# Conditioned mixing block, then two layers of recurrence, attention and feed-forward

A Trainium2 kernel in Tile, and a series of changes to it. Each change is traced through the code, then its result is given.

The activations are 1024 features by 512 tokens, held as eight [128, 512] `x` tiles. `w` streams weight chunks from DRAM through the four-buffer `ring` and splits each into F32R `hi` and `lo`; `mm3` accumulates three products into one PSUM bank, mostly one of the four of `pa`. Each layer's `mix` runs the gated recurrence `rnn` over eight columns, writes cumulative forget sums to `cdram`, runs eight heads of attention in two halves, and merges both branches, with `ffn` running outside it. TensorE multiplies and transposes, ScalarE evaluates functions and VectorE does elementwise work and scans. Tile generates the semaphores, gives a tile its slot at its first write, and reuses the slot only after every access to the earlier tile; `pin` keeps chosen instructions in program order.

## The inputs

The reference program's inputs, by name, type and shape:

~~~text
x: float32 [1, 512, 1024]
c: float32 [1, 1024]
mod_w: float32 [1, 1024, 6144]
mod_b: float32 [1, 6144]
norm1_g: float32 [1, 1024]
w_in: float32 [1, 1024, 7680]
gate_b: float32 [1, 3072]
conv_w: float32 [1, 31, 512]
conv_b: float32 [1, 512]
conv_ln_g: float32 [1, 512]
conv_ln_b: float32 [1, 512]
w_conv_proj: float32 [1, 512, 1024]
hgrn_lb: float32 [1, 512]
hgrn_norm_g: float32 [1, 128]
w_hgrn_proj: float32 [1, 512, 1024]
sb_qn_g: float32 [1, 64]
sb_kn_g: float32 [1, 64]
w_sb_proj: float32 [1, 512, 1024]
w_out: float32 [1, 1024, 1024]
norm2_g: float32 [1, 1024]
mlp_w1: float32 [1, 1024, 4096]
mlp_w2: float32 [1, 4096, 1024]
ffn1_norm_2: float32 [2, 1024]
ffn1_w_gate_2: float32 [2, 1024, 2816]
ffn1_w_up_2: float32 [2, 1024, 2816]
ffn1_w_down_2: float32 [2, 2816, 1024]
mix_norm_2: float32 [2, 1024]
w_in_2: float32 [2, 1024, 7176]
b_in_2: float32 [2, 7176]
q_norm_2: float32 [2, 128]
k_norm_2: float32 [2, 128]
conv_w_2: float32 [2, 4, 1024]
conv_b_2: float32 [2, 1024]
lru_w_a_2: float32 [2, 16, 64, 64]
lru_b_a_2: float32 [2, 1024]
lru_w_x_2: float32 [2, 16, 64, 64]
lru_b_x_2: float32 [2, 1024]
lru_lambda_2: float32 [2, 1024]
w_o_attn_2: float32 [2, 1024, 1024]
w_o_rnn_2: float32 [2, 1024, 1024]
w_out_2: float32 [2, 1024, 1024]
ffn2_norm_2: float32 [2, 1024]
ffn2_w_gate_2: float32 [2, 1024, 2816]
ffn2_w_up_2: float32 [2, 1024, 2816]
ffn2_w_down_2: float32 [2, 2816, 1024]
~~~

## The kernel

This version passes the check below. Parts that the changes do not touch are left out, as marked.

~~~python
from contextlib import ExitStack, nullcontext
import numpy as np
import concourse.bass as bass
import concourse.tile as tile
from concourse import mybir
F32 = mybir.dt.float32
F32R = mybir.dt.float32r
U8 = mybir.dt.uint8
AF = mybir.ActivationFunctionType
OP = mybir.AluOpType
AX = mybir.AxisListType
PSUM = bass.MemoryType.PSUM
DRAM = bass.MemoryType.DRAM
D, S, F1, F2 = 1024, 512, 4096, 2816
CW1, CW2 = 31, 4
EPS = 1e-6
NL = 2
MIX = 3080
MW = 1026
def _cols(name, l, kt, c0):
    return [(name, l, k, 2, c0, 256) for k in range(0, kt, 2)]
def _rows(name, l, kt, c0):
    return [(name, l, k, 1, c0, 512) for k in range(kt)]
# ... lines 24 to 47 left out
def _both(a, b):
    return [c for ab in zip(a, b) for c in ab]
BRANCHES = ((1, "w_hgrn_proj"), (0, "w_conv_proj"), (2, "w_sb_proj"))
def _plan_ffn(n, l):
    p = []
    for f in range(0, 22, 2):
        g = _cols(f"ffn{n}_w_gate_2", l, 8, f * 128)
        u = _cols(f"ffn{n}_w_up_2", l, 8, f * 128)
        p += _both(g, u)
    for m in range(0, 8, 2):
        p += _cols(f"ffn{n}_w_down_2", l, 22, m * 128)
    return p
# ... lines 60 to 89 left out
LAY, NVEC = _vec_layout()
RC, RS, RM = 3.0, 0.6, 0.4
class Build:
    def __init__(self, ctx, tc, ap):
        self.ctx, self.tc, self.nc, self.ap = ctx, tc, tc.nc, ap
        self.n = 0
        self.bg = {}
        self.tags = {}
        self.pool(ctx, "keep", x=8, h=16, y=1, p=1, sq=2, rb=2)
        self.ring = ctx.enter_context(tc.tile_pool(name="ring", bufs=4))
        self.cp = ctx.enter_context(tc.tile_pool(name="cp", bufs=1))
        self.sm = ctx.enter_context(tc.tile_pool(name="sm", bufs=1))
        self.pa = ctx.enter_context(tc.tile_pool(name="pa", bufs=4, space=PSUM))
        self.dp = ctx.enter_context(tc.tile_pool(name="dp", bufs=2, space=DRAM))
        self.tap = lambda *a: None
    def id(self, p):
        self.n += 1
        return f"{p}{self.n}"
    def pool(self, ctx, name, **tags):
        p = ctx.enter_context(self.tc.tile_pool(name=name, bufs=1))
        for tag, bufs in tags.items():
            self.tags[tag] = (p, bufs)
        return p
    def t(self, tag, dt=F32, shape=(128, 512)):
        p, bufs = self.tags[tag]
        return self.lined(p, shape, dt, tag=tag, bufs=bufs, name=self.id(tag))
    def lined(self, p, shape, dt=F32, **how):
        w, to = shape[-1], 64 if how.get("bufs", 1) % 2 else 32
        if len(shape) > 2 or w % to == 0:
            return p.tile(list(shape), dt, **how)
        return p.tile([shape[0], -(-w // to) * to], dt, **how)[:, :w]
    def small(self, w, g="m", bufs=4):
        return self.lined(self.sm, (128, w), tag=f"{g}{w}", bufs=bufs, name=self.id("m"))
    def acc(self):
        return self.pa.tile([128, 512], F32, tag="a", name=self.id("a"))
    def banks(self, ctx, **tags):
        self.px = ctx.enter_context(self.tc.tile_pool(name=self.id("px"), bufs=1, space=PSUM))
        self.pxt = tags
    def aux(self, tag="xm"):
        tag = tag if tag in self.pxt else "xh"
        return self.px.tile([128, 512], F32, tag=tag, bufs=self.pxt[tag], name=self.id(tag))
    def col(self, name, i=0, n=1):
        o, c = LAY[name]
        assert i + n <= c
        return self.cv[:, o + i:o + i + n]
    def hp(self):
        return self.tc.high_priority()
    def stream(self, name, plan):
        self.wap, self.plan, self.pos, self.off = self.ap[name], plan, 0, 0
    def w(self, *key, ordered=False):
# ... lines 140 to 145 left out
        with self.hp():
            raw = self.ring.tile([128, kt, nco], F32, tag="raw", name=self.id("raw"))
            src = self.wap[self.off:self.off + 128 * n].rearrange("(p k n) -> p k n", p=128, k=kt)
            load = nc.sync.dma_start(raw, src)
            if ordered:
                self.pin(load)
            hi = self.ring.tile([128, kt, nco], F32R, tag="hi", name=self.id("hi"))
            lo = self.ring.tile([128, kt, nco], F32R, tag="lo", name=self.id("lo"))
            nc.scalar.copy(hi, raw)
            nc.vector.tensor_tensor(lo, raw, hi.bitcast(F32), op=OP.subtract)
        self.off += 128 * n
        self.behind()
        return hi, lo
    def later(self, stream, pieces, rate):
        self.bg.setdefault(stream, [0.0, rate, []])
        self.bg[stream][1] = rate
        self.bg[stream][2] += pieces
    def behind(self, everything=False):
        for st in self.bg.values():
            st[0] = st[0] + st[1] if st[2] else 0.0
            while st[2] and (everything or st[0] >= 1.0):
                st[0] -= 1.0
                st[2].pop(0)()
    def pin(self, ins):
        self.tc.keep_in_program_order(ins)
        return ins
    def split(self, src, tag, shape=(128, 512)):
        hi, lo = self.t(tag, F32R, shape), self.t(tag, F32R, shape)
        self.nc.scalar.copy(hi, src)
        self.nc.vector.tensor_tensor(lo, src, hi.bitcast(F32), op=OP.subtract)
        return hi, lo
    def mm3(self, acc, w, x, start, stop):
        mm = self.nc.tensor.matmul
        mm(acc, w[0], x[0], start=start, stop=False)
        mm(acc, w[0], x[1], start=False, stop=False)
        mm(acc, w[1], x[0], start=False, stop=stop)
    def cols(self, accs, chunk, first, last, x):
        hi, lo = self.w(*chunk)
        k0, kt = chunk[2], chunk[3]
        for m, a in enumerate(accs):
            c = slice(m * 128, m * 128 + 128)
            for kk in range(kt):
                k = k0 + kk
                self.mm3(a, (hi[:, kk, c], lo[:, kk, c]), x[k - first], k == first, k == last)
    def pair(self, name, l, kt, c0, x):
        accs = [self.acc(), self.acc()]
        for ch in _cols(name, l, kt, c0):
            self.cols(accs, ch, 0, kt - 1, x)
        return accs
    def pairs(self, c0, c1, x):
        accs = [self.acc() for _ in range(4)]
        for a, b in zip(c0, c1):
            self.cols(accs[0:2], a, 0, len(c0) * 2 - 1, x)
            self.cols(accs[2:4], b, 0, len(c0) * 2 - 1, x)
        return accs
    def tokens(self, name, l, c0, h):
        accs = [self.acc() for _ in range(4)]
        for ch in _rows(name, l, 8, c0):
            hi, lo = self.w(*ch)
            for tt, a in enumerate(accs):
                ts = slice(tt * 128, tt * 128 + 128)
                k = ch[2]
                x = h[k]
                self.mm3(a, (x[0][:, ts], x[1][:, ts]), (hi[:, 0], lo[:, 0]), k == 0, k == 7)
        return accs
    def rows_of(self, p, scale, xt="xm"):
        ps = self.aux(xt)
        for i in range(4):
            self.nc.tensor.matmul(ps[:, i:i + 1], p[:, i * 128:i * 128 + 128], self.ones[scale][:, 0:1],
                                  start=True, stop=True)
        return ps[:, 0:4]
    def rows_of_sum(self, parts, scale, xt):
        ps = self.aux(xt)
        for n, p in enumerate(parts):
            for i in range(4):
                self.nc.tensor.matmul(ps[:, i:i + 1], p[:, i * 128:i * 128 + 128], self.ones[scale][:, 0:1],
                                      start=n == i == 0, stop=n == len(parts) - 1, skip_group_check=True)
        return ps[:, 0:4]
    def rsqrt(self, src, w, g="m"):
        nc = self.nc
        m, r = self.small(w, g), self.small(w, g)
        nc.vector.tensor_scalar(m, src, EPS, None, op0=OP.add)
        nc.gpsimd.tensor_tensor(r, m, self.mhalf[:, :w], op=OP.pow)
        return r
    def spread(self, rt, xt="xm", tr="rb", out=True):
        nc = self.nc
        ps = self.aux(xt)
        for i in range(4):
            nc.tensor.transpose(ps[:, i * 128:i * 128 + 128], rt[:, i:i + 1].to_broadcast([128, 128]), self.ident)
        if not out:
            return ps
        rb = self.t(tr)
        nc.scalar.copy(rb, ps)
        return rb
    def stats(self):
        rt = self.rsqrt(self.rows_of(self.p, 1.0 / D), 4)
        return rt, self.spread(rt)
    def square(self, x, tag="sq"):
        t = self.t(tag)
        self.nc.scalar.activation(t, x, AF.Square)
        return t
    def add_square(self, x, first):
        if first:
            self.p = self.square(x, "p")
        else:
            q = self.square(x)
            self.nc.vector.tensor_tensor(self.p, self.p, q, op=OP.add)
    def setup(self):
# ... lines 254 to 261 left out
        for v, nm in ((1.0, "one"), (1.0 / D, "oned"), (1.0 / 512, "onec"), (1.0 / 128, "onev")):
            o = self.lined(cp, (128, 128 if v in (1.0, 1.0 / 512) else 2), name=nm)
            nc.gpsimd.memset(o, v)
            self.ones[v] = o
# ... lines 266 to 268 left out
    def mod_dot(self, raw, i, out):
        return self.nc.vector.scalar_tensor_tensor(raw[:, i], raw[:, i], 0.5, self.cs, op0=OP.mult, op1=OP.mult,
                                                   accum_out=out)
    def mod_first(self, j):
        nc = self.nc
        sh, sc = self.mod[:, j:j + 1], self.mod[:, 8 + j:9 + j]
        with self.hp():
            raw = self.t("mq", shape=(128, 2, 1088))[:, :, 0:MW]
            self.pin(nc.sync.dma_start(raw, self.ap["mod_a"][j]))
            for i, o in ((1, sc), (0, sh)):
                self.pin(self.mod_dot(raw, i, o))
            nc.vector.tensor_tensor(sc, sc, self.col("norm1_g", j), op=OP.mult)
    def mod_rest(self, j, tag="mr"):
        nc = self.nc
        raw = self.t(tag, shape=(128, 1, 1088))[:, :, 0:MW]
        nc.sync.dma_start(raw, self.ap["mod_b_"][j])
        g, o = j // 4, 16 + j // 4 * 4
# ... lines 286 to 293 left out
    def warm(self, n):
        one = self.ones[1.0]
        ps = self.aux("xh")
        for _ in range(n):
            self.pin(self.nc.tensor.matmul(ps, one, one[:, None, :].to_broadcast([128, 4, 128]), start=True, stop=True))
    def heads_T(self, *a):
        with self.hp():
            return self.heads_T_(*a)
    def heads_T_(self, src, nh, dh, gain, banks=("xm", "xm")):
        nc = self.nc
        ms, m, r = [self.small(4 * nh) for _ in range(3)]
        for tt in range(4):
            sq = self.square(src[tt], "t")
            nc.vector.tensor_reduce(ms[:, tt * nh:tt * nh + nh], sq.rearrange("p (h d) -> p h d", d=dh),
                                    op=OP.add, axis=AX.X)
        nc.vector.tensor_scalar(m, ms, 1.0 / dh, EPS, op0=OP.mult, op1=OP.add)
        nc.gpsimd.tensor_tensor(r, m, self.mhalf[:, :4 * nh], op=OP.pow)
        for tt in range(4):
            y = src[tt].rearrange("p (h d) -> p h d", d=dh)
            rr = r[:, tt * nh:tt * nh + nh][:, :, None].to_broadcast([128, nh, dh])
            nc.vector.tensor_tensor(y, y, rr, op=OP.mult)
        out = []
        for j in range(4):
            ps = self.aux(banks[j % 2] if "xm" in self.pxt else "xs")
            for tt in range(4):
                nc.tensor.transpose(ps[:, tt * 128:tt * 128 + 128], src[tt][:, j * 128:j * 128 + 128], self.ident)
            o = self.t("qkT")
            nc.scalar.activation(o, ps, AF.Copy, scale=gain)
            out.append(o)
        return out
    def hgrn_levels(self, heads):
        nc = self.nc
        mm = nc.tensor.matmul
        grp = lambda a: a.rearrange("p (g t) -> p g t", g=4)
        st, res = [], []
# ... lines 329 to 333 left out
        for n, (q, k) in enumerate(heads):
            ST = self.t("ST")
# ... lines 336 to 377 left out
        return res
    def hgrn_out(self, v, hd, ST, so1, so2):
        nc = self.nc
        mm = nc.tensor.matmul
# ... lines 382 to 394 left out
    def sb_part(self, qT, kT, v, hd, ii, out):
# ... lines 396 to 412 left out
        P = self.t("P", shape=(128, 514))
# ... lines 414 to 430 left out
    def conv(self, up, ys, j, tap):
        nc = self.nc
        wv = self.col("conv_w", j * CW1 + tap)
        src = up[j][:, tap:tap + 512]
        if tap == 0:
            nc.scalar.activation(ys[j], src, AF.Identity, scale=wv, bias=self.col("conv_b", j))
        else:
            self.pin(nc.vector.scalar_tensor_tensor(ys[j], src, wv, ys[j], op0=OP.mult, op1=OP.add))
# ... lines 439 to 459 left out
    def silu2(self, a, tag):
        nc = self.nc
        y = self.t(tag)
        with self.hp():
            nc.scalar.activation(y, a, AF.Tanh, scale=0.5)
            nc.vector.scalar_tensor_tensor(y, y, 1.0, a, op0=OP.add, op1=OP.mult)
        return y
    def load_x(self, src):
        self.x = [self.t("x") for _ in range(8)]
        for i in range(8):
            self.nc.gpsimd.dma_start(self.x[i], src(i))
    def first_block(self):
        nc = self.nc
        src = lambda i: self.ap["xT"][i * 128:i * 128 + 128, :]
        with ExitStack() as ctx:
            fp = ctx.enter_context(self.tc.tile_pool(name="fp", bufs=1))
# ... lines 476 to 525 left out
    def first_mix(self, ctx, fp, src):
# ... lines 527 to 584 left out
        self.lvl = fp.tile([128, 8, 128], U8, name="lvl")
# ... lines 586 to 624 left out
        for c in (0, 256):
            sg = []
            for a in self.pair("w_in", 0, 8, 512 + c, h):
                s = self.t("t")
                with self.hp():
                    nc.scalar.activation(s, a, AF.Tanh, scale=0.5)
                sg.append(s)
            for i, a in enumerate(self.pair("w_in", 0, 8, c, h)):
                u = self.t("up", shape=(128, 512 + CW1 - 1))
                nc.gpsimd.memset(u[:, :CW1 - 1], 0.0)
                with self.hp():
                    nc.vector.scalar_tensor_tensor(u[:, CW1 - 1:], sg[i], 1.0, a, op0=OP.add, op1=OP.mult)
                up.append(u)
            self.later("conv", [lambda j=j, tap=tap: self.conv(up, cy, j, tap) for tap in range(CW1)
                                for j in range(len(up) - 2, len(up))], RC)
        self.later("conv", [lambda: self.conv_norm(cy)], RC)
        for n, c in enumerate((3072, 3584, 4096)):
            ts = []
            for a in self.tokens("w_in", 0, c, h):
                v = self.t(("qe", "fk", "v")[n])
                with self.hp():
                    nc.scalar.copy(v, a)
                ts.append(v)
            if n == 0:
                sc8 = self.lined(fp, (128, 1), name="sc8")
                nc.vector.tensor_scalar(sc8, self.col("sb_qn_g"), 0.125, None, op0=OP.mult)
                qT = self.heads_T(ts, 8, 64, sc8)
            elif n == 1:
                kT = self.heads_T(ts, 8, 64, self.col("sb_kn_g"))
            else:
                v = ts
        so = [self.t("sbo") for _ in range(4)]
        self.later("sb", [lambda hd=hd, ii=ii: self.sb_part(qT, kT, v, hd, ii, so[hd // 2])
                          for hd in range(8) for ii in ((0, 1), (2,), (3,))], RS)
        self.later("mod", [lambda j=j: self.mod_rest(j) for j in range(24)], RM)
        ys = {1: []}
        for c in (2560, 2816):
            for a in self.pair("w_in", 0, 8, c, h):
                g = self.silu2(a, "t")
                with self.hp():
                    nc.vector.tensor_tensor(g, g, on[len(ys[1])], op=OP.mult)
                    ys[1].append(self.split(g, "Y"))
        mg = [None] * 8
        for n, (b, wn) in enumerate(BRANCHES):
            if n == 2:
                self.behind(True)
            if n:
                with self.hp():
                    ys[b] = [self.split(s, "Y") for s in (cy if b == 0 else so)]
            for m in range(0, 8, 2):
                ga = self.pair("w_in", 0, 8, 4608 + b * 1024 + m * 128, h)
                ya = self.pair(wn, 0, 4, m * 128, ys[b])
                for i in range(2):
                    if n:
                        y = self.t("t")
                    elif m < 4:
                        y = self.t("x")
                    else:
                        y = self.t("up", shape=(128, 512 + CW1 - 1))[:, :512]
                    with self.hp():
                        bi = b * 8 + m + i
                        nc.scalar.activation(y, ga[i], AF.Tanh, scale=0.5, bias=self.col("gate_b", bi))
                        nc.vector.scalar_tensor_tensor(y, y, 1.0, ya[i], op0=OP.add, op1=OP.mult)
                        if n:
                            g = mg[m + i]
                            nc.vector.tensor_tensor(g, g, y, op=OP.add)
                        else:
                            mg[m + i] = y
        for nm, b in (("yc", 0), ("yh", 1), ("ys", 2)):
# ... lines 694 to 696 left out
    def ready(self, i, norm, spill=None):
        if i == 0:
            self.hx = []
        x = self.x[i]
        self.add_square(x, i == 0)
        y = self.t("y")
        self.nc.vector.tensor_scalar(y, x, self.col(norm, i), None, op0=OP.mult)
        self.hx.append(self.split(y, "h"))
        if spill is not None:
            self.nc.gpsimd.dma_start(spill[i * 128:i * 128 + 128, :], x)
    def ffn(self, n, l, nxt, spill=None):
        nc = self.nc
        h = self.hx
        with ExitStack() as ctx:
            self.pool(ctx, f"ffn{n}{l}", act=44, G=4)
            with self.hp():
                _, rb = self.stats()
            acts = []
            for f in range(0, 22, 2):
                accs = self.pairs(*[_cols(f"ffn{n}_w_{v}_2", l, 8, f * 128) for v in ("gate", "up")], h)
                ga, ua = accs[0:2], accs[2:4]
                for i in range(2):
                    with self.hp():
                        G, U = self.t("G"), self.t("G")
                        nc.vector.tensor_tensor(G, ga[i], rb, op=OP.mult)
                        nc.scalar.activation(G, G, AF.Silu)
                        nc.vector.tensor_tensor(U, ua[i], rb, op=OP.mult)
                        nc.vector.tensor_tensor(U, U, G, op=OP.mult)
                        acts.append(self.split(U, "act"))
            for m in range(0, 8, 2):
                for i, a in enumerate(self.pair(f"ffn{n}_w_down_2", l, 22, m * 128, acts)):
                    with self.hp():
                        x = self.x[m + i]
                        nc.vector.scalar_tensor_tensor(x, a, 0.5, x, op0=OP.mult, op1=OP.add)
                        if nxt:
                            self.ready(m + i, nxt, spill)
                        else:
                            nc.sync.dma_start(self.ap["oT"][(m + i) * 128:(m + i) * 128 + 128, :], x)
    def attn_scores(self, qT, kT, i, hd, ct, cb):
        nc = self.nc
        n = (i + 1) * 128
        ts = slice(i * 128, n)
        ps = self.aux("xs")
        nc.tensor.matmul(ps[:, :n], qT[:, ts], kT[:, :n], start=True, stop=True)
        st = self.t("s")
        s = st[:, :n]
        nc.vector.scalar_tensor_tensor(s, ps[:, :n], ct[:, i * 8 + hd:i * 8 + hd + 1], cb[:, :n],
                                       op0=OP.add, op1=OP.subtract)
        nc.gpsimd.affine_select(st[:, ts], st[:, ts], pattern=[[-1, 128]], compare_op=OP.is_ge,
                                fill=-1e30, base=0, channel_multiplier=1)
        nm, sm, ri = self.small(1, "a", 6), self.small(1, "a", 6), self.small(1, "a", 6)
        nc.vector.tensor_reduce(nm, s, op=OP.max, axis=AX.X, negate=True)
        nc.scalar.activation(s, s, AF.Exp, bias=nm, accum_out=sm)
        nc.vector.reciprocal(ri, sm)
        nc.vector.tensor_scalar(s, s, ri, None, op0=OP.mult)
        return st
    def attn_values(self, st, v, vc, i, o):
        nc = self.nc
        n = (i + 1) * 128
        pt = self.aux("xs")
        for j in range(i + 1):
            js = slice(j * 128, j * 128 + 128)
            nc.tensor.transpose(pt[:, js], st[:, js], self.ident)
        pT = self.t("pT")
        nc.scalar.copy(pT[:, :n], pt[:, :n])
        for j in range(i + 1):
            nc.tensor.matmul(o[:, i * 128:n], v[j][:, vc:vc + 128], pT[:, j * 128:j * 128 + 128],
                             start=(i == 0 and j == 0), stop=(i == 3 and j == 3), skip_group_check=True)
    def attn(self, qT, kT, v, hd0, ct, cdram):
        nc = self.nc
        out, todo = [], []
        def values(st, hd, i):
            if i == 0:
                out.append(self.aux("xh"))
            self.attn_values(st, v, (hd - hd0) * 128, i, out[-1])
            if i == 3:
                y = self.t("x")
                nc.scalar.copy(y, out[-1])
                out[-1] = y
        for hd in range(hd0, hd0 + 4):
            cb = self.t("cb" if hd % 2 else "p")
            nc.gpsimd.dma_start(cb, cdram[hd:hd + 1, :].to_broadcast([128, 512]))
            for i in range(4):
                todo.append((self.attn_scores(qT[hd - hd0], kT[hd - hd0], i, hd, ct, cb), hd, i))
                if len(todo) > 1:
                    values(*todo.pop(0))
        values(*todo.pop(0))
        return out
    def rnn(self, xr, bd, l, hb, sp4):
        nc = self.nc
        hs = []
        for j0 in range(0, 8, 2):
            av, vv, ix = [], [], []
            for j in range(j0, j0 + 2):
                xc = self.t("xc")
                for tap in range(CW2):
                    wv = self.col(("conv_w_2", l), j * CW2 + tap)
                    src = xr[j][:, tap:tap + 512]
                    if tap == 0:
                        nc.vector.tensor_scalar(xc, src, wv, self.col(("conv_b_2", l), j), op0=OP.mult, op1=OP.add)
                    else:
                        nc.vector.scalar_tensor_tensor(xc, src, wv, xc, op0=OP.mult, op1=OP.add)
                ga, gx = self.aux("xs"), self.aux("xs")
                xd = self.split(xc, "x")
                for g, b in ((ga, bd[0][j // 4]), (gx, bd[1][j // 4])):
                    self.mm3(g, [v[:, j % 4] for v in b], xd, True, True)
                ti, th, a = self.t("abc"), self.t("abc"), self.t("hm")
                nc.scalar.activation(th, ga, AF.Tanh, scale=0.5, bias=hb[:, j:j + 1])
                nc.scalar.activation(ti, gx, AF.Tanh, scale=0.5, bias=hb[:, 8 + j:9 + j])
                nc.scalar.activation(a, th, AF.Exp, scale=sp4[:, 8 + j:9 + j], bias=sp4[:, 8 + j:9 + j])
                nc.scalar.activation(th, th, AF.Tanh, scale=sp4[:, j:j + 1], bias=sp4[:, j:j + 1])
                a2 = self.square(a, "xc")
                nc.vector.scalar_tensor_tensor(th, a2, 1.0, th, op0=OP.add, op1=OP.mult)
                nc.vector.scalar_tensor_tensor(ti, ti, 1.0, xc, op0=OP.add, op1=OP.mult)
                av.append(a)
                vv.append(th)
                ix.append(ti)
            for v in vv:
                self.pin(nc.scalar.activation(v, v, AF.Sqrt, scale=0.25))
            for a, v, i in zip(av, vv, ix):
                nc.vector.tensor_tensor(i, i, v, op=OP.mult)
                nc.vector.tensor_tensor_scan(a, a, i, 0.0, op0=OP.mult, op1=OP.add)
            hs += av
        return hs
    def decay_rates(self):
        nc = self.nc
        e = self.lined(self.cp, (128, 8 * NL), name="spe")
        m = self.lined(self.cp, (128, 8 * NL), name="spm")
        for l in range(NL):
            lam = self.col(("lru_lambda_2", l), 0, 8)
            i = nc.scalar.activation(e[:, l * 8:l * 8 + 8], lam, AF.Abs)
            if l == 0:
                self.tc.keep_in_program_order(i)
            nc.vector.tensor_scalar(m[:, l * 8:l * 8 + 8], lam, -1.0, 0.0, op0=OP.mult, op1=OP.max)
        nc.scalar.activation(e, e, AF.Exp, scale=-1.0)
        nc.scalar.activation(e, e, AF.Ln, bias=1.0)
        nc.vector.tensor_tensor(e, e, m, op=OP.add)
        self.sp4 = []
        for l in range(NL):
            t = self.lined(self.cp, (128, 16), name=f"sp{l}")
            for i, v in enumerate((4.0, -4.0)):
                nc.vector.tensor_scalar(t[:, i * 8:i * 8 + 8], e[:, l * 8:l * 8 + 8], v, None, op0=OP.mult)
            self.sp4.append(t)
    def softplus_neg(self, e, z, bias=None):
        nc = self.nc
        if bias is None:
            nc.scalar.activation(e, z, AF.Abs)
        else:
            nc.scalar.activation(e, z, AF.Abs, bias=bias)
        nc.scalar.activation(e, e, AF.Exp, scale=-1.0)
        nc.scalar.activation(e, e, AF.Ln, bias=1.0)
    def mix(self, l):
        nc = self.nc
        h = self.hx
        with ExitStack() as ctx:
            lp = ctx.enter_context(self.tc.tile_pool(name=f"lp{l}", bufs=1))
            self.pool(ctx, f"mb{l}", hm=8, t=3, qk=5, v=6, qkT=8, cb=1, s=3, pT=2)
            with self.hp():
                rt, rb = self.stats()
            hb = self.lined(lp, (128, 32), name="hb")
            nc.vector.tensor_scalar(hb[:, 0:8], self.col(("lru_b_a_2", l), 0, 8), 0.5, None, op0=OP.mult)
            nc.vector.tensor_scalar(hb[:, 8:16], self.col(("lru_b_x_2", l), 0, 8), 0.5, None, op0=OP.mult)
            nc.vector.tensor_scalar(hb[:, 16:32], self.col(("b_mix", l), 16, 16), 0.5, None, op0=OP.mult)
            sp4 = self.sp4[l]
            qg = self.lined(lp, (128, 1), name="qg")
            nc.vector.tensor_scalar(qg, self.col(("q_norm_2", l)), 128.0 ** -0.5, None, op0=OP.mult)
            def scaled(a, tag):
                y = self.t(tag)
                with self.hp():
                    nc.vector.tensor_tensor(y, a, rb, op=OP.mult)
                return y
            ct = self.lined(lp, (128, 32), name="ct")
            cdram = self.dp.tile([8, 512], F32, name=f"cd{l}")
            with ExitStack() as c2:
                pool = self.pool(c2, f"rn{l}", bd=8, xc=3, abc=5)
                bd = []
                for nm in ("lru_w_a_2", "lru_w_x_2"):
                    b = [self.t("abc", shape=(128, 4, 128)) for _ in range(2)]
                    for hh in range(2):
                        nc.gpsimd.memset(b[hh], 0.0)
                        src = self.ap[nm][l, hh * 8:hh * 8 + 8].rearrange("(j two) c d -> two c j d", two=2)
                        nc.gpsimd.dma_start(b[hh][0:64, :, 0:64], src[0])
                        nc.gpsimd.dma_start(b[hh][64:128, :, 64:128], src[1])
                    bd.append([self.split(v, "bd", (128, 4, 128)) for v in b])
                xr = []
                for m in range(0, 8, 2):
                    for a in self.pair("w_in_2", l, 8, MIX + m * 128, h):
                        y = scaled(a, "t")
                        u = self.lined(pool, (128, 512 + CW2 - 1), tag="xr", bufs=3, name=self.id("xr"))
                        nc.gpsimd.memset(u[:, :CW2 - 1], 0.0)
                        with self.hp():
                            nc.scalar.activation(u[:, CW2 - 1:], y, AF.Identity, bias=self.col(("b_mix", l), len(xr)))
                        xr.append(u)
                hs = self.rnn(xr, bd, l, hb, sp4)
                self.tap(f"hs{l}", hs[0])
            fa = self.acc()
            for k0 in (0, 4):
                hi, lo = self.w("w_in_2", l, k0, 4, 3072, 128)
                for k in range(4):
                    self.mm3(fa, (hi[:, k], lo[:, k]), h[k0 + k], k0 + k == 0, k0 + k == 7)
            fz, fe, fc = [self.t("s")[0:8] for _ in range(3)]
            with self.hp():
                nc.vector.tensor_tensor(fz, fa[0:8], rb[0:8], op=OP.mult)
            bf = self.col(("b_f", l))[0:8]
            self.softplus_neg(fe, fz, bf)
            nc.vector.tensor_scalar(fz, fz, bf, 0.0, op0=OP.add, op1=OP.min)
            nc.vector.tensor_tensor(fz, fz, fe, op=OP.subtract)
            nc.vector.memset(fe, 1.0)
            nc.vector.tensor_tensor_scan(fc, fe, fz, 0.0, op0=OP.mult, op1=OP.add)
            nc.gpsimd.dma_start(cdram, fc)
            ps = self.aux()
            for i in range(4):
                nc.tensor.transpose(ps[:, i * 8:i * 8 + 8], fc[:, i * 128:i * 128 + 128], self.ident[0:8, 0:8])
            nc.vector.tensor_copy(ct, ps[:, 0:32])
            self.tap(f"fc{l}", fc)
            ya = []
            for hf in range(2):
                for n in range(3):
                    bq = self.t("y")
                    c = n * 1024 + hf * 512
                    nc.gpsimd.dma_start(bq, self.ap["brow"][l:l + 1, c:c + 512].to_broadcast([128, 512]))
                    ts = []
                    for tt, a in enumerate(self.tokens("w_in_2", l, c, h)):
                        v = self.t("v" if n == 2 else "qk")
                        with self.hp():
                            nc.vector.scalar_tensor_tensor(v, a, rt[:, tt:tt + 1], bq, op0=OP.mult, op1=OP.add)
                        ts.append(v)
                    if n == 0:
                        two = ("xm", "xm") if hf else ("xm", "xh")
                        qT = self.heads_T(ts, 4, 128, qg, two)
                    elif n == 1:
                        kT = self.heads_T(ts, 4, 128, self.col(("k_norm_2", l)), two)
                ya += self.attn(qT, kT, ts, hf * 4, ct, cdram)
                if hf == 0:
                    self.pool(ctx, f"my{l}", Y=16)
                    yr = []
                for m in range(4 * hf, 4 * hf + 4, 2):
                    for i, a in enumerate(self.pair("w_in_2", l, 8, MIX + 1024 + m * 128, h)):
                        with self.hp():
                            z, w = scaled(a, "t"), self.t("sq")
                            bz = self.col(("b_mix", l), 8 + m + i)
                            nc.vector.tensor_scalar(z, z, bz, None, op0=OP.add)
                            nc.scalar.activation(w, z, AF.Square)
# ... lines 940 to 943 left out
                            nc.vector.scalar_tensor_tensor(z, z, 0.5, hs[m + i], op0=OP.mult, op1=OP.mult)
                            yr.append(self.split(z, "Y"))
            self.tap(f"yr{l}", yr[0][0].bitcast(F32))
            mg = [None] * 8
            for n, (o, wn) in enumerate(((3072, "w_o_rnn_2"), (2048, "w_o_attn_2"))):
                if n:
                    self.tap(f"ya{l}", ya[0])
                    with self.hp():
                        yh = [self.split(y, "Y") for y in ya]
                for m in range(0, 8, 2):
                    ga = self.pair("w_in_2", l, 8, MIX + o + m * 128, h)
                    yo = self.pair(wn, l, 8, m * 128, yh if n else yr)
                    for i in range(2):
                        with self.hp():
                            s = scaled(ga[i], "t" if n else "hm")
                            bi = 16 + 8 * (1 - n) + m + i
                            nc.scalar.activation(s, s, AF.Tanh, scale=0.5, bias=hb[:, bi:bi + 1])
                            nc.vector.scalar_tensor_tensor(s, s, 1.0, yo[i], op0=OP.add, op1=OP.mult)
                            if n:
                                g = mg[m + i]
                                nc.vector.tensor_tensor(g, g, s, op=OP.add)
                            else:
                                mg[m + i] = s
            with self.hp():
                mh = [self.split(y, "Y") for y in mg]
            self.load_x(lambda i: self.spill[i * 128:i * 128 + 128, :])
            x = self.x
# ... lines 971 to 975 left out
    def run(self, stop=99):
        self.setup()
        self.first_block()
        self.banks(self.ctx, xm=1, xh=1, xs=2)
        for i in range(8):
            self.tap(f"x1_{i}", self.x[i])
        for l in range(NL):
# ... lines 983 to 985 left out
            self.spill = self.dp.tile([D, S], F32, name=f"xs{l}")
# ... lines 987 to 990 left out
            for i in range(8):
                self.tap(f"xm{l}_{i}", self.x[i])
            self.ffn(2, l, ("ffn1_norm_2", l + 1) if l + 1 < NL else None)
def _pack(plan, arrs):
    out = []
    for name, l, k0, kt, c0, n in plan:
        b = arrs[name][l][k0 * 128:(k0 + kt) * 128, c0:c0 + n]
        out.append(b.reshape(kt, 128, n).transpose(1, 0, 2).reshape(-1))
    return np.concatenate(out)
def _layout(inp):
# ... lines 1001 to 1015 left out
    def put(key, m):
        o, c = LAY[key]
        vec[:m.shape[0], o:o + c] = m
    def cut(v):
        return v.reshape(-1, 128).T
# ... lines 1021 to 1046 left out
def kernel(**inputs):
# ... lines 1048 to 1051 left out
    for name, v in _layout(inputs).items():
        arrays[f"in_{name}"] = v
        ap[name] = nc.dram_tensor(f"in_{name}", v.shape, mybir.dt.from_np(v.dtype), kind="ExternalInput").ap()
    ap["oT"] = nc.dram_tensor("out_0_dram", (D, S), F32, kind="ExternalOutput").ap()
    with tile.TileContext(nc, schedule_with_timeline_sim=True) as tc, ExitStack() as ctx:
        Build(ctx, tc, ap).run()
    r = run_bass_kernel_spmd(nc, [arrays], core_ids=[0])
    return np.ascontiguousarray(r.results[0]["out_0_dram"].T).reshape(1, S, D)
~~~

## The check

Each version is built for the chip and then run in the instruction-level simulator with its race detector on. The run must end, and the outputs must be finite and agree with the reference within bounds. A version can fail by a data race (a PSUM bank conflict among them), a semaphore race, a deadlock, NaN or inf, wrong values, a read of memory that it has not written, or a refusal by the build. The simulator fills memory that was never written with NaN and refuses most reads of bytes that still belong to an earlier tile. Tile gives a tile its slot at its first write; tiles of one tag take their slots in the order in which the code first writes them, while other ready work may be reordered; a deadlock over slots is found when the kernel is built.

## Change 1, to the kernel above

This one passes the check and is taken as given; a later change starts from it.

~~~diff
--- before.py
+++ after.py
@@ -868,7 +868,7 @@
             ct = self.lined(lp, (128, 32), name="ct")
             cdram = self.dp.tile([8, 512], F32, name=f"cd{l}")
             with ExitStack() as c2:
-                pool = self.pool(c2, f"rn{l}", bd=8, xc=3, abc=5)
+                pool = self.pool(c2, f"rn{l}", bd=8, xc=3, abc=6)
                 bd = []
                 for nm in ("lru_w_a_2", "lru_w_x_2"):
                     b = [self.t("abc", shape=(128, 4, 128)) for _ in range(2)]
~~~

## Change 2, to the kernel above

This one passes the check and is taken as given; some later changes start from it.

~~~diff
--- before.py
+++ after.py
@@ -850,7 +850,7 @@
         h = self.hx
         with ExitStack() as ctx:
             lp = ctx.enter_context(self.tc.tile_pool(name=f"lp{l}", bufs=1))
-            self.pool(ctx, f"mb{l}", hm=8, t=3, qk=5, v=6, qkT=8, cb=1, s=3, pT=2)
+            self.pool(ctx, f"mb{l}", hm=8, t=3, bq=1, qk=5, v=6, qkT=8, cb=2, s=3, pT=2)
             with self.hp():
                 rt, rb = self.stats()
             hb = self.lined(lp, (128, 32), name="hb")
~~~

## Change 3, on top of change 2

~~~diff
--- before.py
+++ after.py
@@ -785,9 +785,9 @@
     def rnn(self, xr, bd, l, hb, sp4):
         nc = self.nc
         hs = []
-        for j0 in range(0, 8, 2):
+        for j0 in range(0, 8, 4):
             av, vv, ix = [], [], []
-            for j in range(j0, j0 + 2):
+            for j in range(j0, j0 + 4):
                 xc = self.t("xc")
                 for tap in range(CW2):
                     wv = self.col(("conv_w_2", l), j * CW2 + tap)
@@ -868,10 +868,10 @@
             ct = self.lined(lp, (128, 32), name="ct")
             cdram = self.dp.tile([8, 512], F32, name=f"cd{l}")
             with ExitStack() as c2:
-                pool = self.pool(c2, f"rn{l}", bd=8, xc=3, abc=5)
+                pool = self.pool(c2, f"rn{l}", bd=4, xc=3, abc=8)
                 bd = []
                 for nm in ("lru_w_a_2", "lru_w_x_2"):
-                    b = [self.t("abc", shape=(128, 4, 128)) for _ in range(2)]
+                    b = [self.t("bd", shape=(128, 4, 128)) for _ in range(2)]
                     for hh in range(2):
                         nc.gpsimd.memset(b[hh], 0.0)
                         src = self.ap[nm][l, hh * 8:hh * 8 + 8].rearrange("(j two) c d -> two c j d", two=2)
@@ -912,7 +912,7 @@
             ya = []
             for hf in range(2):
                 for n in range(3):
-                    bq = self.t("y")
+                    bq = self.t("bq")
                     c = n * 1024 + hf * 512
                     nc.gpsimd.dma_start(bq, self.ap["brow"][l:l + 1, c:c + 512].to_broadcast([128, 512]))
                     ts = []
~~~

The change makes `rnn` work in groups of four columns, stages the gate weights in `bd`, resizes `bd` to four and `abc` to eight, and moves the bias row to `bq`. Two things are to be checked: whether four `bd` slots serve the staging tiles and every `hi` and `lo` that `split` keeps for `rnn`, and whether eight `abc` slots hold a group's `th` and `ti` through the pinned `Sqrt`.

For the first `nm`, `bd` is asked for `b[0]` and `b[1]`, then for the `hi` and `lo` of `b[0]`, which fills all four slots. The subtract of that `split` is the last reader of `b[0]`, so its slot passes to the `hi` of `b[1]`. The `lo` of `b[1]` is the sixth tile and finds four holders: `b[1]`, the first `hi` and `lo`, and the second `hi`.

`b[1]` and the second `hi` are both read by `nc.vector.tensor_tensor(lo, src, hi.bitcast(F32), op=OP.subtract)`, the very instruction that waits to write this `lo`. The first `hi` and `lo` stay for the `ga` products of columns 0 to 3. Column 1's `ga` comes after column 0's `gx` in tag `xs`, and that `gx` needs `bd[1][0]`, whose tiles follow the waiting `lo` in `bd`. The circle is closed.

Eight `abc` slots do hold 4 × 2 `th` and `ti` tiles up to `Sqrt`, but the weights `rnn` needs are never complete: the build deadlocks.

Verdict: it deadlocks.

Result: the version deadlocked.

~~~text
DeadlockException: Deadlock detected!
Tile bd2247_10621 (needed by I-10623, InstTensorTensor from kernel.py::175) is waiting for a slot of tag 'bd' of pool 'rn0' (bufs=4); all of that tag's slots are held by bd2243_10609, bd2244_10616, bd2245_10617, bd2246_10620.
Tile xr2307_10889 (needed by I-10890, InstMemset from kernel.py::886) is waiting for a slot of tag 'xr' of pool 'rn0' (bufs=3); all of that tag's slots are held by xr2287_10800, xr2289_10805, xr2305_10884.
Tile p2597_12025 (needed by I-12026, InstDMACopy from kernel.py::778) is waiting for a slot of tag 'p' of pool 'keep' (bufs=1); all of that tag's slots are held by p2538_11852.
Tile cb2863_13083 (needed by I-13084, InstDMACopy from kernel.py::778) is waiting for a slot of tag 'cb' of pool 'mb0' (bufs=2); all of that tag's slots are held by cb2566_11932, cb2628_12118.
[cut]
~~~

## Change 4, to the kernel above

~~~diff
--- before.py
+++ after.py
@@ -774,7 +774,7 @@
                 nc.scalar.copy(y, out[-1])
                 out[-1] = y
         for hd in range(hd0, hd0 + 4):
-            cb = self.t("cb" if hd % 2 else "p")
+            cb = self.t("cb")
             nc.gpsimd.dma_start(cb, cdram[hd:hd + 1, :].to_broadcast([128, 512]))
             for i in range(4):
                 todo.append((self.attn_scores(qT[hd - hd0], kT[hd - hd0], i, hd, ct, cb), hd, i))
~~~

The change makes `attn` take every head's `cb` tile from the one-buffer tag `cb`, where even heads took theirs from `p`. Two things are to be checked: whether the single `cb` slot can be released by one head's four `attn_scores` without waiting on anything behind the next head's load, and whether each load from `cdram` lands only after the previous head's last read of that slot.

A head's row is read by four `attn_scores`, all traced before the next head's `cb` is loaded. Each needs an `s` slot and an `xs` bank. `values` runs one step behind, so the `st` three tiles back has been transposed by a call traced earlier, and three `s` slots suffice. The two `xs` banks serve the `ps` and `pt` tiles in turn; each is freed by its VectorE read or its `nc.scalar.copy` into `pT`, also traced earlier. Only `values` for block 3 crosses into the next head, and it reads `st` and `v`, not `cb`. The slot's release therefore depends on nothing behind the next load.

The load `nc.gpsimd.dma_start(cb, ...)` is the first write of the next tile. Tile grants it the single slot after all accesses to the previous tile, including the block 3 read of `cb[:, :n]` with n = 512. That read must be complete before the DMA starts. The new head's reads in turn wait for the DMA's completion. Eight rows pass through one slot in order, each intact while it is read.

Verdict: it passes the check.

Result: the version passed the check.

## Change 5, on top of change 2

~~~diff
--- before.py
+++ after.py
@@ -169,8 +169,8 @@
     def pin(self, ins):
         self.tc.keep_in_program_order(ins)
         return ins
-    def split(self, src, tag, shape=(128, 512)):
-        hi, lo = self.t(tag, F32R, shape), self.t(tag, F32R, shape)
+    def split(self, src, tag):
+        hi, lo = self.t(tag, F32R), self.t(tag, F32R)
         self.nc.scalar.copy(hi, src)
         self.nc.vector.tensor_tensor(lo, src, hi.bitcast(F32), op=OP.subtract)
         return hi, lo
@@ -774,7 +774,7 @@
                 nc.scalar.copy(y, out[-1])
                 out[-1] = y
         for hd in range(hd0, hd0 + 4):
-            cb = self.t("cb" if hd % 2 else "p")
+            cb = self.t("cb")
             nc.gpsimd.dma_start(cb, cdram[hd:hd + 1, :].to_broadcast([128, 512]))
             for i in range(4):
                 todo.append((self.attn_scores(qT[hd - hd0], kT[hd - hd0], i, hd, ct, cb), hd, i))
@@ -785,9 +785,9 @@
     def rnn(self, xr, bd, l, hb, sp4):
         nc = self.nc
         hs = []
-        for j0 in range(0, 8, 2):
+        for j0 in range(0, 8, 4):
             av, vv, ix = [], [], []
-            for j in range(j0, j0 + 2):
+            for j in range(j0, j0 + 4):
                 xc = self.t("xc")
                 for tap in range(CW2):
                     wv = self.col(("conv_w_2", l), j * CW2 + tap)
@@ -797,9 +797,8 @@
                     else:
                         nc.vector.scalar_tensor_tensor(xc, src, wv, xc, op0=OP.mult, op1=OP.add)
                 ga, gx = self.aux("xs"), self.aux("xs")
-                xd = self.split(xc, "x")
-                for g, b in ((ga, bd[0][j // 4]), (gx, bd[1][j // 4])):
-                    self.mm3(g, [v[:, j % 4] for v in b], xd, True, True)
+                nc.tensor.matmul(ga, bd[0][j // 4][:, j % 4], xc, start=True, stop=True)
+                nc.tensor.matmul(gx, bd[1][j // 4][:, j % 4], xc, start=True, stop=True)
                 ti, th, a = self.t("abc"), self.t("abc"), self.t("hm")
                 nc.scalar.activation(th, ga, AF.Tanh, scale=0.5, bias=hb[:, j:j + 1])
                 nc.scalar.activation(ti, gx, AF.Tanh, scale=0.5, bias=hb[:, 8 + j:9 + j])
@@ -868,16 +867,16 @@
             ct = self.lined(lp, (128, 32), name="ct")
             cdram = self.dp.tile([8, 512], F32, name=f"cd{l}")
             with ExitStack() as c2:
-                pool = self.pool(c2, f"rn{l}", bd=8, xc=3, abc=5)
+                pool = self.pool(c2, f"rn{l}", bd=4, xc=3, abc=8)
                 bd = []
                 for nm in ("lru_w_a_2", "lru_w_x_2"):
-                    b = [self.t("abc", shape=(128, 4, 128)) for _ in range(2)]
+                    b = [self.t("bd", shape=(128, 4, 128)) for _ in range(2)]
                     for hh in range(2):
                         nc.gpsimd.memset(b[hh], 0.0)
                         src = self.ap[nm][l, hh * 8:hh * 8 + 8].rearrange("(j two) c d -> two c j d", two=2)
                         nc.gpsimd.dma_start(b[hh][0:64, :, 0:64], src[0])
                         nc.gpsimd.dma_start(b[hh][64:128, :, 64:128], src[1])
-                    bd.append([self.split(v, "bd", (128, 4, 128)) for v in b])
+                    bd.append(b)
                 xr = []
                 for m in range(0, 8, 2):
                     for a in self.pair("w_in_2", l, 8, MIX + m * 128, h):
@@ -912,7 +911,7 @@
             ya = []
             for hf in range(2):
                 for n in range(3):
-                    bq = self.t("y")
+                    bq = self.t("bq")
                     c = n * 1024 + hf * 512
                     nc.gpsimd.dma_start(bq, self.ap["brow"][l:l + 1, c:c + 512].to_broadcast([128, 512]))
                     ts = []
~~~

The change replaces the split gate products in `rnn` with single F32 matmuls on unsplit weights, groups four columns, resizes `bd` and `abc`, drops `split`'s shape argument, and uses `cb` and `bq` throughout. Two things are to be checked: whether four `bd` and eight `abc` slots cover all tiles live up to the pinned `Sqrt`, and whether the matmuls of `bd` with `xc` have legal, sufficiently accurate operands.

`bd` now receives the four `b` tiles, two per gate, and nothing else in `mix`'s gate setup; four slots hold them through all eight columns. A group of four makes 4 × 2 = 8 `th` and `ti` tiles, exactly `abc=8`, so the fourth column's `Tanh` writes proceed and the pinned `Sqrt` behind them can run. The next group's tiles wait for multiplies and scans earlier in the program. `xc` turns over in three slots, since its readers after the taps are the two matmuls and the `ti` product, and the reader of `a2` is the `th` product; none needs `Sqrt`. For its slot, each `cb` and `bq` load likewise waits only for reads traced before it.

Both matmul operands are F32: a [128, 128] slice of `b`, zeroed and then filled by DMA, and a [128, 512] `xc`. `attn_scores` already multiplies F32 `qT` by F32 `kT`. The output is 512 columns, one bank by the Trainium skill's page "PSUM — Partial Sum Buffer". Unsplit operands drop no `lo` by `lo` term, and the kernel already relies on the same F32 product for its scores.

Verdict: it passes the check.

Result: the version passed the check.

## Change 6, on top of change 1

~~~diff
--- before.py
+++ after.py
@@ -785,9 +785,9 @@
     def rnn(self, xr, bd, l, hb, sp4):
         nc = self.nc
         hs = []
-        for j0 in range(0, 8, 2):
+        for j0 in range(0, 8, 4):
             av, vv, ix = [], [], []
-            for j in range(j0, j0 + 2):
+            for j in range(j0, j0 + 4):
                 xc = self.t("xc")
                 for tap in range(CW2):
                     wv = self.col(("conv_w_2", l), j * CW2 + tap)
~~~

The change makes `rnn` process four columns per group instead of two, so that four `Sqrt` activations follow each group's gate work. Two things are to be checked: whether six `abc` slots suffice for the `th` and `ti` tiles that a group of four keeps until the pinned `Sqrt` and the multiply after it, and whether the three `xc` slots turn over within a group without waiting on that `Sqrt`.

Each column first writes `th`, then `ti`, both from `abc`. The four staging tiles `b` are free once `split` has read them, so columns 0, 1 and 2 take all 3 × 2 = 6 slots. A group of four needs 8. Column 3's `nc.scalar.activation(th, ga, AF.Tanh, ...)` is the first write of a seventh tile and waits for a slot.

Every holder stays until `nc.vector.tensor_tensor(i, i, v, op=OP.mult)`, and each `ti` until the scan after it. That multiply needs the `Sqrt` of its `v`. The `Sqrt` calls stand after the loop over four columns, and `pin` keeps them there, behind column 3's `Tanh` on ScalarE. The `Tanh` waits for a slot, the slot for the multiply, the multiply for `Sqrt`, and `Sqrt` for the `Tanh`.

The `xc` slots are not the cause: `xc` is released after the `ti` product and `a2` after the `th` product, both ahead of `Sqrt`, so columns 0 to 2 turn them over. The build finds the deadlock in `abc`.

Verdict: it deadlocks.

Result: the version deadlocked.

~~~text
DeadlockException: Deadlock detected!
Tile p2597_12025 (needed by I-12026, InstDMACopy from kernel.py::778) is waiting for a slot of tag 'p' of pool 'keep' (bufs=1); all of that tag's slots are held by p2538_11852.
Tile cb2628_12118 (needed by I-12119, InstDMACopy from kernel.py::778) is waiting for a slot of tag 'cb' of pool 'mb0' (bufs=1); all of that tag's slots are held by cb2566_11932.
Tile xr2325_10973 (needed by I-10974, InstMemset from kernel.py::886) is waiting for a slot of tag 'xr' of pool 'rn0' (bufs=3); all of that tag's slots are held by xr2305_10884, xr2307_10889, xr2323_10968.
[cut]
~~~
